# A change to a kernel

A Trainium2 kernel in raw Bass. Each change is traced through the code before it is run; then its result is given, and at the end why.

## The inputs

From the reference program:

~~~python
D_MODEL = 4096
BATCH = 1
SEQ = 256
DEPTH = 1
DEC_BATCH = 1
DEC_SEQ = 32
PAST_LEN = 128
CHUNK = 64
N_META = 16
EPS = 1e-6
V_HEAD = 128
QK_NOPE = 128
QK_ROPE = 64
Q_LORA = 1536
KV_LORA = 512
MLA_HEADS = (D_MODEL // 2) // V_HEAD
MLA_WIDTH = MLA_HEADS * V_HEAD
ATTN_SCALE = (QK_NOPE + QK_ROPE) ** -0.5
ROPE_THETA = 10000.0
Q_BLOCK = 128
ML_DV = 512
ML_DQK = 256
ML_HEADS = (D_MODEL // 2) // ML_DV
ML_WIDTH = ML_HEADS * ML_DV
ML_BLOCK = 16
D_MIX = MLA_WIDTH + ML_WIDTH
OFF_CQ = 0
OFF_CKV = OFF_CQ + Q_LORA
OFF_KPE = OFF_CKV + KV_LORA
OFF_MQ = OFF_KPE + QK_ROPE
OFF_MK = OFF_MQ + ML_HEADS * ML_DQK
OFF_MV = OFF_MK + ML_HEADS * ML_DQK
OFF_MO = OFF_MV + ML_WIDTH
OFF_MI = OFF_MO + ML_WIDTH
OFF_MF = OFF_MI + ML_HEADS
OFF_ZA = OFF_MF + ML_HEADS
OFF_ZB = OFF_ZA + MLA_WIDTH
IN_COLS = OFF_ZB + ML_WIDTH
kernel_name = 'hymba_mla_mlstm_streaming_step'
_drawn_inputs = setup_inputs
def setup_inputs(seed: int = 0) -> dict:
    key = jax.random.key(seed)
    ks = jax.random.split(key, 24)
    nrm = lambda k, shape, s=1.0: s * jax.random.normal(k, shape, jnp.float32)
    gain = lambda k, shape: 1.0 + 0.02 * jax.random.normal(k, shape, jnp.float32)
    return {
        'x_prompt': nrm(ks[0], (BATCH, SEQ, D_MODEL)),
        'x_sample': nrm(ks[1], (DEC_BATCH, DEC_SEQ, D_MODEL)),
        'cache_ckv': nrm(ks[2], (DEC_BATCH, PAST_LEN, KV_LORA)),
        'cache_kpe': nrm(ks[3], (DEC_BATCH, PAST_LEN, QK_ROPE)),
        'state_C': nrm(ks[4], (DEC_BATCH, ML_HEADS, ML_DQK, ML_DV), 0.1),
        'state_n': nrm(ks[5], (DEC_BATCH, ML_HEADS, ML_DQK), 0.5),
        'state_m': nrm(ks[6], (DEC_BATCH, ML_HEADS)),
        'meta_tokens': nrm(ks[7], (N_META, D_MODEL)),
        'norm_gain': gain(ks[8], (D_MODEL,)),
        'w_in': nrm(ks[9], (D_MODEL, IN_COLS), D_MODEL ** -0.5),
        'b_igate': nrm(ks[10], (ML_HEADS,), 0.1),
        'b_fgate': 3.0 + nrm(ks[11], (ML_HEADS,), 0.1),
        'q_a_norm': gain(ks[12], (Q_LORA,)),
        'w_q_up': nrm(ks[13], (Q_LORA, MLA_HEADS * (QK_NOPE + QK_ROPE)), Q_LORA ** -0.5),
        'q_nope_norm': gain(ks[14], (QK_NOPE,)),
        'q_rope_norm': gain(ks[15], (QK_ROPE,)),
        'kv_a_norm': gain(ks[16], (KV_LORA,)),
        'k_rope_norm': gain(ks[17], (QK_ROPE,)),
        'w_kv_up': nrm(ks[18], (KV_LORA, MLA_HEADS * (QK_NOPE + V_HEAD)), KV_LORA ** -0.5),
        'k_nope_norm': gain(ks[19], (QK_NOPE,)),
        'ml_out_norm': gain(ks[20], (ML_HEADS, ML_DV)),
        'w_out': nrm(ks[21], (D_MIX, D_MODEL), D_MIX ** -0.5),
    }
def setup_inputs(seed=0):
    import zlib
    import numpy as np
    out = dict(_drawn_inputs(seed))
    spreads = {}
    factors = {'q_a_norm': 8.0,
     'q_nope_norm': 8.0,
     'q_rope_norm': 8.0,
     'kv_a_norm': 2.787,
     'k_rope_norm': 2.83,
     'k_nope_norm': 8.0,
     'ml_out_norm': 8.0}
    for name, (base, spread) in spreads.items():
        noise = np.random.default_rng([zlib.crc32(name.encode()), seed]).standard_normal(out[name].shape)
        drawn = base * np.exp(spread * noise) if base else spread * noise
        out[name] = __import__('jax').numpy.asarray(drawn.astype(out[name].dtype))
    for name, factor in factors.items():
        out[name] = (out[name] * factor).astype(out[name].dtype)
    return out
~~~

## The kernel

This version passes the check below. Parts that the changes do not touch are left out, as marked.

~~~python
from contextlib import ExitStack
import concourse.bass as bass
import numpy as np
from concourse import mybir
D_MODEL = 4096
SEQ, DEC, PAST, N_META = 256, 32, 128, 16
KV_LORA, Q_LORA, ROPE = 512, 1536, 64
MLA_HEADS, NOPE, V_HEAD = 16, 128, 128
ML_HEADS, DQK, DV = 4, 256, 512
OFF_CQ = 0
OFF_CKV = OFF_CQ + Q_LORA
OFF_KPE = OFF_CKV + KV_LORA
# ... lines 13 to 23 left out
P = 128
NT = N_META + SEQ + DEC
NQ = SEQ + DEC
NKV = NT + PAST
C_SAMPLE = N_META + SEQ
KT = D_MODEL // P
KQ = Q_LORA // P
KC = KV_LORA // P
TOK = [(0, 128), (128, 128), (256, 48)]
TAIL = C_SAMPLE - 256
QT = [(0, 128), (128, 128), (256, 32)]
MQT = [(0, 112), (112, 128), (240, 48)]
MLW = [(0, 288), (288, 176), (464, 48)]
RAW_SLOTS = 4
HL_SLOTS = 4
AHEAD = HL_SLOTS - 1
X_ORDER = (2, 0, 1)
XH = (slice(0, D_MODEL // 2), slice(D_MODEL // 2, D_MODEL))
X_PARTS = 4
U_CQ = 0
U_CKV = U_CQ + 3 * KT
U_NAR = U_CKV + KT
NAR_UNITS = 8
U_PAIR = U_NAR + NAR_UNITS
PAIR_UNITS = KQ + KC
U_ML = U_PAIR + (MLA_HEADS // 2) * PAIR_UNITS
U_GATE = U_ML + ML_HEADS * 2 * KT
U_OUT = U_GATE + 12 * KT
PHASES = [
# ... lines 53 to 60 left out
    ("ml0qk", 1, (1, 1, 1, 1, 2, 4, 3, 3)),
    ("rows", 1, (0, 0, 0, 0, 1, 1, 1, 1)),
    ("ml0v", 1, (1, 1, 1, 1, 0, 0, 0, 0)),
    ("ml", 3, (2, 2, 2, 2, 4, 5, 6, 5)),
    ("gate0", 1, (1, 1, 1, 1, 4, 5, 6, 5)),
    ("gates", 5, (1, 1, 1, 1, 1, 1, 1, 1)),
    ("nout", 1, (1, 0, 0, 0, 0, 0, 0, 0)),
    ("gate11", 1, (0, 0, 0, 0, 1, 1, 1, 1)),
    ("out0", 1, (1, 1, 1, 1, 0, 0, 0, 0)),
    ("out", 7, (1, 1, 1, 1, 1, 1, 1, 0)),
    ("outlast", 1, (0, 0, 0, 0, 1, 1, 1, 0)),
]
def bank_base():
    base, total = {}, [0] * 8
    for name, times, uses in PHASES:
        base[name] = (list(total), uses)
        total = [t + times * u for t, u in zip(total, uses)]
    return base
BASE = bank_base()
def use(phase, bank, nth=0, i=0):
    before, uses = BASE[phase]
    return before[bank] + nth + i * uses[bank]
CONST_PARTS = [("ident", 128), ("blockones", 128), ("ones", 128), ("rot", 128), ("dup", 128),
# ... lines 84 to 93 left out
def shape_constants():
# ... lines 95 to 98 left out
    part("ident")[:] = np.eye(P, dtype=np.float32)
# ... lines 100 to 124 left out
def hymba_step(nc, x_prompt, x_sample, cache_ckv, cache_kpe, state_C, state_n, state_m, meta, norm_gain,
               w_in, b_ig, b_fg, q_a, w_qu, q_nope, q_rope, kv_a, k_rope, w_kvu, k_nope, ml_out, w_out,
               consts, mlmask,
               y_p, y_s, ckv_p, kpe_p, C_p, n_p, m_p, ckv_s, kpe_s, C_s, n_s, m_s):
# ... lines 129 to 132 left out
    with ctx:
        def keep(stack):
            return lambda name, shape, dt=f32: stack.enter_context(nc.sbuf_tensor(name, shape, dt))
        def sem(name):
            return ctx.enter_context(nc.semaphore(name))
        sb = keep(ctx)
        raw = sb("raw", [P, RAW_SLOTS, 1024])
        whi = sb("whi", [P, HL_SLOTS, 512], f32r)
        wlo = sb("wlo", [P, HL_SLOTS, 512], f32r)
# ... lines 142 to 146 left out
        attnT = sb("attnT", [P, MLA_HEADS, NQ])
# ... lines 148 to 150 left out
        ident, blockones, ones, rot, dup = c("ident"), c("blockones"), c("ones"), c("rot"), c("dup", 64)
# ... lines 152 to 164 left out
        cqhi = sb2("cqhi", [P, KQ, NQ], f32r)
        cqlo = sb2("cqlo", [P, KQ, NQ], f32r)
# ... lines 167 to 169 left out
        qn = sb2("qn", [P, 2, NQ])
        qp = sb2("qp", [P, NQ])
        kn = sb2("kn", [P, 2, NKV])
        vt = sb2("vt", [P, 4, 2 * V_HEAD])
        sqb = sb2("sqb", [P, 3 * NQ])
        rsb = sb2("rsb", [P, 3 * NQ])
# ... lines 176 to 201 left out
        hT = sb3("hT", [P, 16, NQ])
# ... lines 203 to 231 left out
        sg = sb3("sg", [P, 4, NQ])
        gt = sb3("gt", [P, 4, NQ])
        p3.close()
        p4 = ExitStack()
        keep(p4)("hT_", [P, 16, NQ])
        yT = keep(p4)("yT", [P, 4, NQ])
        ytok = keep(p4)("ytok", [P, 3, 512])
        xres = keep(p4)("xres", [P, 3, 512])
# ... lines 240 to 242 left out
        mhi = keep(p5)("mhi", [P, KT, NQ], f32r)
        keep(p5)("meta_gap", [P, KT * N_META])
        mlo = keep(p5)("mlo", [P, KT, NQ], f32r)
        p5.close()
        bank = [ctx.enter_context(nc.psum_tensor(f"bank{b}", [P, 512], f32)) for b in range(8)]
        full = [sem(f"bank{b}_full") for b in range(8)]
        free = [sem(f"bank{b}_free") for b in range(8)]
        raw_in = [sem(f"raw{s}_in") for s in range(RAW_SLOTS)]
        hi_done = sem("hi_done")
        lo_done = sem("lo_done")
        unit_used = sem("unit_used")
        const_in, grows_in, eps_set = sem("const_in"), sem("grows_in"), sem("eps_set")
        xrow_in = [sem(f"xrow{t}_in") for t in (0, "1_left", 2, "1_right")]
        xbias_d = sem("x_bias_done")
        xsq, xln, xrstd, xscaled, xhi_d = (sem(n) for n in ("x_squares", "x_ln", "x_rstd", "x_scaled", "x_hi"))
        cq_sq, cq_ssm, cq_rs, cq_n, cq_hi, cq_lo = (sem(n) for n in (
            "cq_squares", "cq_summed", "cq_rstd", "cq_normed", "cq_hi", "cq_lo"))
        ck_sq, ck_ssm, ck_rs, ck_n, ck_hi, ck_lo = (sem(n) for n in (
            "ckv_squares", "ckv_summed", "ckv_rstd", "ckv_normed", "ckv_hi", "ckv_lo"))
        cache_in = sem("cache_in")
        kp_sq, kp_rs, kp_c, kp_a, kp_n = (sem(n) for n in (
            "kpe_squares", "kpe_rstd", "kpe_cos", "kpe_added", "kpe_normed"))
        kp_st, kp_zero, kp_rows, ck_out, ck_tail_out, kp_out = (sem(n) for n in (
            "kpe_stored", "kpe_zeroed", "kpe_rows", "ckv_out", "ckv_tail_out", "kpe_out"))
        gsc_d = sem("scaled_gains")
        q_sq, q_rs, q_fin = (sem(n) for n in ("q_squares", "q_rstd", "q_normed"))
        k_sq, k_rs, k_fin = (sem(n) for n in ("k_squares", "k_rstd", "k_normed"))
        qp_c, qp_a, qp_fin = (sem(n) for n in ("qpe_cos", "qpe_added", "qpe_normed"))
        v_ev = sem("v_evict")
        mx, ex, pn, pt_d = (sem(n) for n in ("neg_max", "exp_done", "probs_normed", "probT_minor"))
        mask_in, gb_in = sem("mask_in"), sem("gate_bias_in")
        r_v, r_abs, r_e, r_l, r_c, r_em = (sem(n) for n in ("row_vec", "row_abs", "row_exp", "row_ln", "ccol_done", "emcol_done"))
        m_out = sem("m_out")
        mh_d, e_d, e_x, e_m, p_d = (sem(n) for n in ("Mh_done", "E_diff", "E_exp", "E_masked", "Pt_done"))
        nml_s, nml_d, wt_p, wt_d, wt_x, wt_m, wi_d, dec_d, kws_d = (sem(n) for n in (
            "nML_prompt", "nML_sample", "wtmp_prompt", "wtmp_sample", "wtmp_exp", "wtmp_masked", "wi_done",
            "decay_done", "kws_done"))
        qw_z, qw_d = sem("qw_zero"), sem("qw_done")
        C0_in, Cp_out, Cs_out = sem("C0_in"), sem("C_prompt_out"), sem("C_sample_out")
        den_d, dab_d, dmx_d, din_d = (sem(n) for n in ("den_copied", "den_abs", "den_max", "den_inv"))
        hsq_d, hln_d, hrs_d, hf_d = (sem(n) for n in ("h_squares", "h_ln", "h_rstd", "h_factor"))
# ... lines 284 to 290 stand in the diff
        w_kvu_t = w_kvu.rearrange("(k p) c -> p k c", p=P)
        w_out_t = w_out.rearrange("(k p) c -> p k c", p=P)
        w_qk_t = w_in[:, OFF_MQ:OFF_MV].rearrange("(k p) (s c) -> p k s c", p=P, s=2)
        block = ctx.enter_context(nc.Block())
        @block.sync
        def _(sp):
            def load(b, slot, dst, src):
                if not isinstance(b, int) or b >= RAW_SLOTS:
                    sp.wait_ge(lo_done, 2 * b - 2 * RAW_SLOTS + 2)
                sp.dma_start(dst, src).then_inc(raw_in[slot], 16)
            def group(b0, col, src=w_in_t, blocks=KT // 2, width=512, first=0):
                for n in range(first, blocks):
                    s = n % RAW_SLOTS
                    dst = raw[:, s, 0:2 * width].rearrange("p (k c) -> p k c", k=2)
                    load(b0 + n, s, dst, src[:, 2 * n:2 * n + 2, ds(col, width)])
# ... lines 306 to 308 left out
            with sp.Fori(1, 3) as i:
                group(i * (KT // 2), OFF_CQ + i * 512)
            group(U_CKV // 2, OFF_CKV)
            for n in range(NAR_UNITS // 2):
                b = U_NAR // 2 + n
                dst = raw[:, n % RAW_SLOTS, 0:8 * 72].rearrange("p (k c) -> p k c", k=8)
                load(b, n % RAW_SLOTS, dst[:, :, 0:ROPE], w_in_t[:, 8 * n:8 * n + 8, OFF_KPE:OFF_KPE + ROPE])
                load(b, n % RAW_SLOTS, dst[:, :, ROPE:72], w_in_t[:, 8 * n:8 * n + 8, OFF_MI:OFF_MI + 8])
            def pair(b0, n):
                for m in range(KQ // 2):
                    s = m % RAW_SLOTS
                    dst = raw[:, s, 0:768].rearrange("p (k c) -> p k c", k=2)
                    load(b0 + m, s, dst, w_qu_t[:, 2 * m:2 * m + 2, ds(n * 384, 384)])
                for m in range(KC // 2):
                    s = (KQ // 2 + m) % RAW_SLOTS
                    dst = raw[:, s, :].rearrange("p (k c) -> p k c", k=2)
                    load(b0 + KQ // 2 + m, s, dst, w_kvu_t[:, 2 * m:2 * m + 2, ds(n * 512, 512)])
            pair(U_PAIR // 2, 0)
            with sp.Fori(1, MLA_HEADS // 2) as n:
                pair(U_PAIR // 2 + n * (PAIR_UNITS // 2), n)
            def ml(b0, h):
                for n in range(KT // 2):
                    s = n % RAW_SLOTS
                    for q in range(2):
                        dst = raw[:, s, 512 * q:512 * q + 512].rearrange("p (s c) -> p s c", s=2)
                        load(b0 + n, s, dst, w_qk_t[:, 2 * n + q, :, ds(h * DQK, DQK)])
                group(b0 + KT // 2, OFF_MV + h * DV)
            with sp.Fori(0, ML_HEADS) as h:
# ... lines 337 to 341 left out
            for g, off in enumerate((OFF_ZA, OFF_MO, OFF_ZB)):
                with sp.Fori(0 if g else 1, 4) as i:
                    group(U_GATE // 2 + g * 2 * KT + i * (KT // 2), off + i * 512)
            with sp.Fori(0, 8) as i:
                group(U_OUT // 2 + i * (KT // 2), i * 512, w_out_t)
# ... lines 347 to 355 left out
        def landed(before, local, extra=0, dmas=1):
# ... lines 357 to 360 left out
        def parts(local, width):
            src, hi, lo = raw_unit(local, width), whi[:, local % HL_SLOTS, 0:width], wlo[:, local % HL_SLOTS, 0:width]
# ... lines 363 to 367 left out
        def steps(n, now, after, hooks=lambda k: None):
# ... lines 369 to 375 left out
        def _(act):
# ... lines 377 to 381 left out
            for half, t in enumerate((1, 3)):
                act.dma_start(xt[1][:, XH[half]], x_prompt[0, 112:240, XH[half]]).then_inc(xrow_in[t], 16)
            junk = attnT[:, :, :].rearrange("p a b -> p (a b)")
            def unit(u, local, t, width=512):
                if local % 2 == 0:
                    act.wait_ge(raw_in[(local // 2) % RAW_SLOTS], t)
                if not (isinstance(u, int) and u < HL_SLOTS):
                    act.wait_ge(unit_used, u - HL_SLOTS + 2)
                for src, hi, _ in parts(local, width):
# ... lines 391 to 393 left out
            for done, t in enumerate(X_ORDER):
# ... lines 395 to 406 left out
                else:
                    act.wait_ge(xrow_in[t], 32)
                    if done:
                        act.wait_ge(xsq, done)
                    nc.scalar.activation(junk[0:n, 0:D_MODEL], xt[t][0:n, :], ACT.Square,
                                         accum_out=xss[0:n, t:t + 1]).then_inc(xsq, 1)
                    act.wait_ge(xsq, done + 1)
                nc.scalar.activation(xrs[0:n, t:t + 1], xss[0:n, t:t + 1], ACT.Ln, scale=1.0 / D_MODEL,
                                     bias=(xbias if t == 1 else epsc)[0:n, :]).then_inc(xln, 1)
                act.wait_ge(xln, done + 1)
# ... lines 417 to 427 left out
            def cq_evict(i):
                for ct in (0, 2):
                    act.wait_ge(full[ct], use("cq", ct, 0, i) + 1)
                    nc.scalar.copy(cqraw[:, ds(i * 4 + ct, 1), :], bank[ct][:, 0:NQ]).then_inc(free[ct], 1)
# ... lines 432 to 461 left out
            def rstd(dst, src, scale, bank_no, used, done):
                act.wait_ge(full[bank_no], used + 1)
                nc.scalar.activation(dst, src, ACT.Ln, scale=scale, bias=epsc[:, :]).then_inc(free[bank_no], 1)
                act.wait_ge(free[bank_no], used + 1)
                nc.scalar.activation(dst, dst, ACT.Exp, scale=-0.5).then_inc(done, 1)
# ... lines 467 to 530 left out
            def attn_evict(phase, i, j, h):
                act.wait_ge(full[5], use(phase, 5, 2 + h, i) + 1)
                nc.scalar.copy(attnT[:, ds(2 * j + h, 1), :], bank[5][:, 0:NQ]).then_inc(free[5], 1)
# ... lines 534 to 656 left out
            def mix(t):
                src = attnT[:, t, :] if t < 16 else hT[:, t - 16, :]
                nc.scalar.copy(mhi[:, t, :], src).then_inc(mix_hi, 1)
            def mix_attention(k):
                if k == 0:
                    act.wait_ge(gm_d, 4 * 4)
                if 1 <= k <= 16:
                    act.wait_ge(unit_used, U_GATE + 11 * KT + (k - 1) + 2)
# ... lines 665 to 674 left out
            def y_evict(phase, i, g):
                for ct in (0, 2):
# ... lines 677 to 679 left out
                    nc.scalar.copy(yT[:, ct, :], bank[ct][:, 0:NQ]).then_inc(free[ct], 1)
# ... lines 681 to 687 left out
        def _(dve):
            tt, ts_, stt = nc.vector.tensor_tensor, nc.vector.tensor_scalar, nc.vector.scalar_tensor_tensor
            nc.vector.memset(epsc[:, :], EPS).then_inc(eps_set, 1)
            def unit(u, local, width=512):
# ... lines 692 to 694 left out
                ins.then_inc(lo_done, 1)
            for done, t in enumerate(X_ORDER):
                n = TOK[t][1]
                if done == 2:
# ... lines 699 to 701 left out
                    ts_(xbias[:, :], xss[:, 3:4], 1.0 / D_MODEL, EPS, ALU.mult, ALU.add).then_inc(xbias_d, 1)
                dve.wait_ge(xrstd, done + 1)
# ... lines 704 to 713 left out
            def cq_evict(i):
                for ct in (1, 3):
                    dve.wait_ge(full[ct], use("cq", ct, 0, i) + 1)
                    nc.vector.tensor_copy(cqraw[:, ds(i * 4 + ct, 1), :], bank[ct][:, 0:NQ]).then_inc(free[ct], 1)
# ... lines 718 to 769 left out
            def latent(k):
# ... lines 771 to 778 left out
                if k == 7:
                    dve.wait_ge(full[7], use("latent", 7, 1) + 1)
                    tt(rope2[:, :], bank[7][:, 0:NT], sinT, ALU.mult).then_inc(free[7], 1)
# ... lines 782 to 791 left out
            def q_evict(phase, i, n):
                for t in range(3):
                    dve.wait_ge(full[t], use(phase, t, 0, i) + 1)
                    dst = qn[:, t, :] if t < 2 else qp[:, :]
                    nc.vector.tensor_copy(dst, bank[t][:, 0:NQ]).then_inc(free[t], 1)
            def q_norm(phase, i, n):
# ... lines 798 to 801 left out
                tt(rope2[:, 0:NQ], bank[7][:, 0:NQ], sinT[:, N_META:NT], ALU.mult).then_inc(free[7], 1)
                stt(rope1[:, 0:NQ], qp[:, :], gsc[:, 1:2], cosT[:, N_META:NT], ALU.mult, ALU.mult).then_inc(qp_c, 1)
# ... lines 804 to 885 left out
            def row_hooks(k):
                if k == 3:
                    dve.wait_ge(gb_in, 48)
                    dve.wait_ge(full[4], use("rows", 4) + 1)
                    ts_(R["ig"][:, 0:NT], bank[4][0:ML_HEADS, 0:NT], gate_b[:, 0:1], None, ALU.add).then_inc(free[4], 1)
                    dve.wait_ge(full[5], use("rows", 5) + 1)
                    ts_(R["xf"][:, 0:NT], bank[5][0:ML_HEADS, 0:NT], gate_b[:, 1:2], None, ALU.add).then_inc(free[5], 1)
                    nc.vector.memset(R["crow"][:, :], 0.0).then_inc(r_v, 1)
                if k == 5:
# ... lines 895 to 899 left out
                    scan(R["bsum"], R["lf"], 0, C_SAMPLE, 0.0, (ALU.add, ALU.add), R["crow"]).then_inc(r_v, 1)
                    scan(R["bsum"], R["lf"], C_SAMPLE, NT, 0.0, (ALU.add, ALU.add), R["crow"]).then_inc(r_v, 1)
                if k == 6:
                    dve.wait_ge(r_v, 4)
                    tt(R["crow"][:, 0:NT], R["ig"][:, 0:NT], R["bsum"][:, 0:NT], ALU.subtract).then_inc(r_v, 1)
# ... lines 905 to 909 left out
                if k == 7:
                    dve.wait_ge(r_v, 8)
                    tt(R["mrow"][:, 0:NT], R["bsum"][:, 0:NT], R["Mrow"][:, 0:NT], ALU.add).then_inc(r_v, 1)
# ... lines 913 to 925 left out
            def mlstm(phase, i, h):
                first = isinstance(h, int) and h == 0
                def hooks(k):
                    if k == 0:
                        dve.wait_ge(free[6], use("rows", 6) + 1)
                        ts_(Mh[:, :], R["Mrow"][:, :], ident[0:ML_HEADS, ds(h, 1)], None, ALU.mult).then_inc(mh_d, 1)
                    if k == 3:
# ... lines 933 to 937 left out
                        ts_(wtmp[:, 0:3], ccol[:, :, ds(h, 1)].rearrange("p t a -> p (t a)"), nML[:, 0:1], 0.0,
                            ALU.add, ALU.min).then_inc(wt_p, 1)
                        ts_(wtmp[:, 3:4], ccol[:, 2, ds(h, 1)], nML[:, 1:2], 0.0, ALU.add, ALU.min).then_inc(wt_d, 1)
# ... lines 941 to 944 left out
                    if k == 5:
                        dve.wait_ge(wt_x, h + 1)
                        tt(wtmp[:, :], wtmp[:, :], c("rowmask"), ALU.mult).then_inc(wt_m, 1)
# ... lines 948 to 956 left out
                        for d in range(2):
                            tt(qw[:, d, TAIL:48], mqT[:, d, C_SAMPLE:NT], wi[:, :], ALU.mult).then_inc(qw_d, 1)
                    if k == 7:
                        dve.wait_ge(full[5], use(phase, 5, 0, i) + 1)
                        dve.wait_ge(e_m, 2 * h + 2)
                        tt(Pt[:, 0:464], bank[5][:, 0:464], E[:, 0:464], ALU.mult).then_inc(p_d, 1)
                        tt(Pt[0:48, 464:512], bank[5][0:48, 464:512], E[0:48, 464:512], ALU.mult).then_inc(free[5], 1)
                        dve.wait_ge(full[4], use(phase, 4, 1, i) + 1)
                        nc.vector.tensor_copy(vtok[0:48, 2, :], bank[4][0:48, :]).then_inc(free[4], 1)
                    if k == 14:
# ... lines 967 to 973 left out
                        tt(dinv[:, :], dinv[:, :], emcol[:, :, ds(h, 1)].rearrange("p t a -> p (t a)"),
# ... lines 975 to 977 left out
                    if k == 19:
                        dve.wait_ge(hrs_d, h + 1)
                        tt(hfac[:, :], dinv[:, :], hss[:, :], ALU.mult).then_inc(hf_d, 1)
                        dve.wait_ge(hf_d, h + 1)
                        for t, (_, n) in enumerate(MQT):
# ... lines 983 to 985 left out
                    if k == 24:
                        for e in range(4):
                            b = 4 + e
                            dve.wait_ge(full[b], use(phase, b, (3, 2, 3, 3)[e], i) + 1)
                            ts_(hT[:, ds(4 * h + e, 1), :], bank[b][:, 0:NQ], G[:, ds(G_MLO + 4 * h + e, 1)], None,
                                ALU.mult).then_inc(free[b], 1)
                    if k == 30:
                        dve.wait_ge(C0_in, 16 * (h + 1))
                        dve.wait_ge(dec_d, h + 1)
                        for d in range(2):
                            b = 5 + d
                            dve.wait_ge(full[b], use(phase, b, 4 + d, i) + 1)
                            stt(Cout[:, 2 + d, :], C0[:, d, :], decay[:, :], bank[b][:, :], ALU.mult, ALU.add)\
# ... lines 999 to 1001 left out
                        stt(ncol[:, ds(8 + 2 * h, 2)], G[:, ds(G_N0 + 2 * h, 2)], decay[:, :], bank[7][:, 2:4],
                            ALU.mult, ALU.add).then_inc(free[7], 1)
                return hooks
            with dve.Fori(0, 3) as h:
# ... lines 1006 to 1012 left out
            def silu(phase, i, g, b0=0):
                for ct in range(4):
                    dve.wait_ge(sg_d, 4 * g + ct + 1)
                    tt(gt[:, ct, :], bank[b0 + ct][:, 0:NQ], sg[:, ct, :], ALU.mult).then_inc(free[b0 + ct], 1)
            steps(KT, big_units(U_GATE), big_units(U_GATE + KT), mlstm("gate0", 0, 3))
            silu("gate0", 0, 0)
            with dve.Fori(0, 5) as g:
# ... lines 1020 to 1024 left out
            def mix(t):
                dve.wait_ge(mix_hi, t + 1)
                src = attnT[:, t, :] if t < 16 else hT[:, t - 16, :]
                tt(mlo[:, t, :], src, mhi[:, t, :].bitcast(f32), ALU.subtract).then_inc(mix_lo, 1)
# ... lines 1029 to 1034 left out
            steps(KT, big_units(U_GATE + 11 * KT), big_units(U_OUT), last_gate)
            silu("gate11", 0, 11, 4)
            steps(KT, big_units(U_OUT), big_units(U_OUT + KT), lambda k: mix(16 + k) if k < 16 else None)
            def y_evict(phase, i, g):
                for ct in (1, 3):
# ... lines 1040 to 1042 left out
                    nc.vector.tensor_copy(yT[:, ct, :], bank[ct][:, 0:NQ]).then_inc(free[ct], 1)
            def add_rows(phase, i, g):
                for t, (_, n) in enumerate(QT):
                    b = 4 + t
                    dve.wait_ge(full[b], use(phase, b, 0, i) + 1)
                    tt(ytok[0:n, t, :], bank[b][0:n, :], xres[0:n, t, :], ALU.add).then_inc(free[b], 1)
            y_evict("out0", 0, 0)
            def out_hooks(g):
                def hooks(k):
                    if k == 4:
                        dve.wait_ge(xres_in, g * 48 + 48)
                        add_rows("out", g, g)
                return hooks
            with dve.Fori(0, 6) as g:
                steps(KT, big_units(U_OUT + KT + g * KT), big_units(U_OUT + 2 * KT + g * KT), out_hooks(g))
                y_evict("out", g, g + 1)
                dve.wait_ge(y_out, g * 48 + 48)
            steps(KT, big_units(U_OUT + 7 * KT), None, out_hooks(6))
# ... lines 1061 to 1067 stand in the diff
            def mm3(out, w_hi, w_lo, m_hi, m_lo, start, stop, opens=False, **kw):
                ins = mm(out, w_hi, m_hi, start=start, stop=False, **kw)
                if opens:
                    ins.then_inc(unit_used, 1)
                mm(out, w_hi, m_lo, start=False, stop=False, **kw)
                return mm(out, w_lo, m_hi, start=False, stop=stop, **kw)
            def apart():
                pe.sem_inc(passed_pe, 1)
            def fill(phase, b, nth=0, i=0):
                before = use(phase, b, nth, i)
                if not (isinstance(before, int) and before == 0):
                    pe.wait_ge(free[b], before)
            pe.wait_ge(const_in, 16)
            pe.wait_ge(grows_in, 16 * 11)
            tr(bank[4][:, 0:G_ROWS], Grows[:, :], ident[0:G_ROWS, 0:G_ROWS]).then_inc(full[4], 1)
            def x_tile(k):
                b = 4 + k % 4
                fill("x", b, k // 4)
                for t, (c0, n) in enumerate(TOK):
                    if t == 0 and k % (KT // X_PARTS) == 0:
                        pe.wait_ge(xscaled, 3 + k // (KT // X_PARTS))
                    ins = tr(bank[b][:, c0:c0 + n], xt[t][0:n, k * P:(k + 1) * P], ident[0:n, 0:n])
                ins.then_inc(full[b], 1)
            def group(u, phase, nth, i, c0, hooks=lambda k: None, a_hi=xhi, a_lo=xlo, ready=None, x_ready=False,
                      queries=0, b0=0):
                n = NT - c0
                for k in range(KT):
                    pe.wait_ge(lo_done, u + k + 1)
# ... lines 1096 to 1099 left out
                    for ct in range(4):
                        if k == 0:
                            fill(phase, b0 + ct, nth, i)
                        s = slice(ct * P, ct * P + P)
                        skip = N_META if ct < queries else 0
                        mc = slice(0, NQ) if a_hi is mhi else slice(c0 + skip, NT)
                        ins = mm3(bank[b0 + ct][:, skip:n], whi[:, k % HL_SLOTS, s], wlo[:, k % HL_SLOTS, s],
# ... lines 1107 to 1109 left out
                    if k < KT - 1:
                        ins.then_inc(unit_used, 1)
# ... lines 1112 to 1115 left out
            with pe.Fori(1, 3) as i:
                group(i * KT, "cq", 0, i, N_META)
            def cq_squares(k):
                if 2 <= k < 2 + KQ:
                    t = k - 2
                    if t == 0:
                        fill("ckv", 4)
                    pe.wait_ge(cq_sq, t + 1)
                    ins = mm(bank[4][:, 0:NQ], ones, sq3[:, t % 3, :], start=t == 0, stop=t == KQ - 1)
                    ins.then_inc(full[4] if t == KQ - 1 else cq_ssm, 1)
            group(U_CKV, "ckv", 0, 0, 0, cq_squares)
            for k in range(NAR_UNITS):
                pe.wait_ge(lo_done, U_NAR + k + 1)
                if k == 0:
                    fill("narrow", 0)
                for q in range(4):
                    s = slice(72 * q, 72 * q + 72)
                    kk = 4 * k + q
                    ins = mm3(bank[0][0:72, 0:NT], whi[:, k % HL_SLOTS, s], wlo[:, k % HL_SLOTS, s],
                              xhi[:, kk, :], xlo[:, kk, :], kk == 0, kk == KT - 1, kk == 0)
                ins.then_inc(full[0] if k == NAR_UNITS - 1 else unit_used, 1)
                if k == 2:
                    fill("latent", 5)
# ... lines 1139 to 1142 left out
                if k == 4:
                    pe.wait_ge(cache_in, 48)
                    fill("latent", 4)
                    for t in range(KC):
                        ins = tr(bank[4][:, t * P:t * P + P], cacher[:, t * P:t * P + P], ident)
                    ins.then_inc(full[4], 1)
                    fill("latent", 7)
                    tr(bank[7][:, 0:P], cacher[:, 512:640], ident).then_inc(full[7], 1)
            def q_units(n, phase, i, hooks):
                for k in range(KQ):
                    pe.wait_ge(lo_done, U_PAIR + n * PAIR_UNITS + k + 1)
                    if isinstance(n, int):
                        pe.wait_ge(cq_lo, k + 1)
                    for t in range(3):
                        if k == 0:
                            fill(phase, t, 0, i)
                        def cols(w):
                            return w[:, k % HL_SLOTS, P * t:P * t + P]
                        ins = mm3(bank[t][:, 0:NQ], cols(whi), cols(wlo), cqhi[:, k, :], cqlo[:, k, :],
# ... lines 1162 to 1164 left out
                    if k < KQ - 1:
                        ins.then_inc(unit_used, 1)
                    hooks(k)
            def kv_units(n, phase, i, hooks):
                for k in range(KC):
                    slot = (KQ + k) % HL_SLOTS
                    pe.wait_ge(lo_done, U_PAIR + n * PAIR_UNITS + KQ + k + 1)
                    last = k == KC - 1
                    for h, b in ((0, 3), (1, 0)):
                        if k == 0:
                            fill(phase, b, (0, 1)[h], i)
                        s = slice(256 * h, 256 * h + P)
                        ins = mm3(bank[b][:, 0:NKV], whi[:, slot, s], wlo[:, slot, s], ckhi[:, k, :], cklo[:, k, :],
# ... lines 1178 to 1182 left out
                    for t, c0 in enumerate((0, P, 2 * P, NT)):
                        m = P
                        b, half = 1 + t // 2, t % 2
# ... lines 1186 to 1188 left out
                        cs = slice(c0, c0 + m)
# ... lines 1190 to 1195 left out
                    if not last:
                        ins.then_inc(unit_used, 1)
                    hooks(KQ + k)
            def q_squares(phase, i, n):
# ... lines 1200 to 1208 left out
                mm(bank[7][:, 0:NQ], rotq[:, :], qp[:, :], start=True, stop=True).then_inc(full[7], 1)
# ... lines 1210 to 1268 left out
            def transposes(phase, i, j, h):
# ... lines 1270 to 1273 left out
                tr(bank[6][:, 384:416], prob[0:DEC, 480:608], ident[0:DEC, 0:DEC]).then_inc(full[6], 1)
# ... lines 1275 to 1278 left out
                tr(bank[7][0:48, 288:320], prob[0:DEC, 432:480], ident[0:DEC, 0:DEC]).then_inc(full[7], 1)
# ... lines 1280 to 1336 left out
            def mlstm(phase, i, h):
                blocks = [slice(at, at + w) for at, w in MLW]
                def hooks(k):
                    if k == 1:
# ... lines 1341 to 1345 left out
                        fill(phase, 6, 0, i)
                        for t in range(2):
                            for d in range(2):
                                ins = tr(bank[6][:, 256 * t + P * d:256 * t + P * d + P],
                                         mkT[:, d, TOK[t][0]:TOK[t][0] + P], ident)
                        ins.then_inc(full[6], 1)
                        fill(phase, 7, 0, i)
                        apart()
                        for d in range(2):
                            ins = tr(bank[7][0:48, P * d:P * d + P], mkT[:, d, 256:NT], ident)
                        ins.then_inc(full[7], 1)
                    if k == 3:
                        fill(phase, 5, 0, i)
                        for t, (c0, n) in enumerate(TOK):
# ... lines 1360 to 1363 left out
                    if k == 6:
                        for t, b, nth in ((0, 6, 1), (1, 7, 1), (2, 4, 1)):
                            c0, n = TOK[t]
                            fill(phase, b, nth, i)
                            apart()
                            for e in range(4):
                                ins = tr(bank[b][0:n, P * e:P * e + P], mvT[:, e, c0:c0 + n], ident)
                            ins.then_inc(full[b], 1)
                    if k == 12:
# ... lines 1373 to 1379 left out
                        for q, (q0, m) in enumerate(MQT):
                            b = 5 + q
                            fill(phase, b, (1, 2, 2)[q], i)
                            for t in range(q + 1):
                                at = MLW[t][0] + q0 - (NQ - MLW[t][1])
# ... lines 1385 to 1391 left out
                        fill(phase, 4, 2, i)
                        for q, (q0, m) in enumerate(MQT):
                            m = P if q == 0 else m
                            for t in range(q + 1):
                                at = MLW[t][0] + q0 - (NQ - MLW[t][1])
# ... lines 1397 to 1404 left out
                    if k == 22:
                        for q in range(3):
                            pe.wait_ge(free[5 + q], use(phase, 5 + q, (1, 2, 2)[q], i) + 1)
                        for e in range(4):
                            b = 4 + e
                            fill(phase, b, (3, 2, 3, 3)[e], i)
                            for q, (q0, m) in enumerate(MQT):
                                ins = tr(bank[b][:, q0:q0 + m], hn[0:m, q, P * e:P * e + P], ident[0:m, 0:m])
                            ins.then_inc(full[b], 1)
                    if k == 25:
                        pe.wait_ge(kws_d, 2 * h + 2)
                        for d in range(2):
                            b = 5 + d
                            fill(phase, b, 3 + d, i)
# ... lines 1419 to 1423 left out
                    if k == 28:
                        for d in range(2):
                            b = 5 + d
                            fill(phase, b, 4 + d, i)
                            mm(bank[b][:, :], kws[0:48, 3, P * d:P * d + P], vtok[0:48, 2, :], start=True, stop=True)\
                                .then_inc(full[b], 1)
                        fill(phase, 7, 4, i)
# ... lines 1431 to 1443 left out
            with pe.Fori(0, 3) as h:
# ... lines 1445 to 1447 left out
            with pe.Fori(0, 5) as g:
                group(U_GATE + KT + g * (2 * KT), "gates", 0, g, N_META, b0=4)
                group(U_GATE + 2 * KT + g * (2 * KT), "gates", 0, g, N_META)
            def normalisers(k):
                if k == 4:
                    pe.wait_ge(free[7], use("gates", 7))
                    fill("nout", 0)
                    tr(bank[0][0:16, 0:P], ncol[:, :], ident).then_inc(full[0], 1)
            group(U_GATE + 11 * KT, "gate11", 0, 0, N_META, normalisers, b0=4)
            group(U_OUT, "out0", 0, 0, N_META, a_hi=mhi, a_lo=mlo, ready=mix_lo)
            def y_rows(phase, i):
                for b in range(4):
                    pe.wait_ge(free[b], use(phase, b, 0, i) if phase == "out" else use("outlast", b))
                for t, (q0, m) in enumerate(QT):
                    b = 4 + t
                    fill(phase, b, 0, i)
# ... lines 1464 to 1473 stand in the diff
            def apart():
                pool.sem_inc(passed_pool, 1)
            def rows_of(v, n):
                return v.rearrange("(r c) -> r c", c=P) if n > 1 else v.rearrange("(a c) -> a c", a=1)
            pool.dma_start(Grows[G_X:G_X + 32, :], rows_of(norm_gain, 32)).then_inc(grows_in, 16)
            pool.dma_start(Grows[G_QA:G_QA + 12, :], rows_of(q_a, 12)).then_inc(grows_in, 16)
            pool.dma_start(Grows[G_KVA:G_KVA + 4, :], rows_of(kv_a, 4)).then_inc(grows_in, 16)
            pool.dma_start(Grows[G_MLO:G_MLO + 16, :], ml_out.rearrange("h (r c) -> (h r) c", c=P)).then_inc(grows_in, 16)
            pool.dma_start(Grows[G_QN:G_QN + 1, :], rows_of(q_nope, 1)).then_inc(grows_in, 16)
            pool.dma_start(Grows[G_KN:G_KN + 1, :], rows_of(k_nope, 1)).then_inc(grows_in, 16)
            for half in range(2):
                s = slice(64 * half, 64 * half + 64)
# ... lines 1486 to 1499 left out
            for t in range(KQ):
                if t >= 3:
                    pool.wait_ge(cq_ssm, t - 2)
                tt(sq3[:, t % 3, :], cqraw[:, t, :], cqraw[:, t, :], ALU.mult).then_inc(cq_sq, 1)
# ... lines 1504 to 1506 left out
            for t in range(KC):
                if t >= 2:
                    pool.wait_ge(ck_ssm, t - 1)
                tt(sq2[:, t % 2, 0:NT], ckvf[:, t, :], ckvf[:, t, :], ALU.mult).then_inc(ck_sq, 1)
            pool.wait_ge(free[6], use("latent", 6) + 1)
            pool.wait_ge(full[5], use("latent", 5) + 1)
            tt(sqk0, kpr, kpr, ALU.mult).then_inc(kp_sq, 1)
            pool.wait_ge(kp_c, 1)
            pool.wait_ge(free[7], use("latent", 7, 1) + 1)
            tt(rope1[:, :], rope1[:, :], rope2[:, :], ALU.add).then_inc(kp_a, 1)
            pool.wait_ge(kp_a, 1)
            pool.wait_ge(kp_rs, 1)
            tt(kpe_n, rope1[:, :], rs2[:, 1, 0:NT], ALU.mult).then_inc(kp_n, 1)
            def q_square(phase, i, n):
                for t in range(3):
                    pool.wait_ge(free[t], use(phase, t, 0, i) + 1)
                    src = qn[:, t, :] if t < 2 else qp[:, :]
                    tt(sq3[:, t, :], src, src, ALU.mult).then_inc(q_sq, 1)
            def k_square(phase, i, n):
                for t, b in ((0, 3), (1, 0)):
# ... lines 1527 to 1529 left out
                    tt(sq2[:, t, :], kn[:, t, :], kn[:, t, :], ALU.mult).then_inc(k_sq, 1)
            def q_turn(phase, i, n):
                pool.wait_ge(qp_c, n + 1)
                pool.wait_ge(free[7], use(phase, 7, 0 if phase == "bulk0" else 3, i) + 1)
                tt(rope1[:, 0:NQ], rope1[:, 0:NQ], rope2[:, 0:NQ], ALU.add).then_inc(qp_a, 1)
                pool.wait_ge(qp_a, n + 1)
                pool.wait_ge(q_rs, 3 * n + 3)
                tt(qp[:, :], rope1[:, 0:NQ], rs3[:, 2, :], ALU.mult).then_inc(qp_fin, 1)
# ... lines 1538 to 1557 left out
            with pool.Fori(0, 7) as j:
# ... lines 1559 to 1571 left out
            def mlstm(phase, i, h):
# ... lines 1573 to 1576 left out
                tt(E[:, 0:464], E[:, 0:464], mask[:, 0:464], ALU.mult).then_inc(e_m, 1)
                tt(E[0:48, 464:512], E[0:48, 464:512], mask[0:48, 464:512], ALU.mult).then_inc(e_m, 1)
# ... lines 1579 to 1583 left out
            with pool.Fori(0, 3) as h:
# ... lines 1585 to 1588 left out
            def apply(phase, i, dst, at, src, b0=0):
                for ct in range(4):
                    pool.wait_ge(free[b0 + ct], use(phase, b0 + ct, 0, i) + 1)
                    tt(dst[:, ds(at + ct, 1), :], dst[:, ds(at + ct, 1), :], src[:, ct:ct + 1, :], ALU.mult)\
# ... lines 1593 to 1608 left out
            def fetch_x(g):
                cs = ds(g * 512, 512)
                pool.dma_start(xres[:, 0, :], x_prompt[0, 0:128, cs]).then_inc(xres_in, 16)
                pool.dma_start(xres[:, 1, :], x_prompt[0, 128:256, cs]).then_inc(xres_in, 16)
                pool.dma_start(xres[0:DEC, 2, :], x_sample[0, :, cs]).then_inc(xres_in, 16)
            def store_y(phase, i, g):
                cs = ds(g * 512, 512)
                for t, dst in enumerate((y_p[0, 0:128, cs], y_p[0, 128:256, cs], y_s[0, :, cs])):
                    pool.wait_ge(free[4 + t], use(phase, 4 + t, 0, i) + 1)
                    apart()
                    pool.dma_start(dst, ytok[0:QT[t][1], t, :]).then_inc(y_out, 16)
            pool.wait_ge(n_out, 32)
            fetch_x(0)
            with pool.Fori(0, 7) as g:
                store_y("out", g, g)
                fetch_x(g + 1)
            store_y("outlast", 0, 7)
            pool.wait_ge(y_out, 8 * 48)
            pool.wait_ge(Cp_out, 4 * 16)
            pool.wait_ge(Cs_out, 4 * 16)
            pool.wait_ge(m_out, 32)
            pool.wait_ge(ck_out, 32)
            pool.wait_ge(ck_tail_out, 32)
            pool.wait_ge(kp_out, 4 * 16)
_INS = ["x_prompt", "x_sample", "cache_ckv", "cache_kpe", "state_C", "state_n", "state_m", "meta_tokens",
        "norm_gain", "w_in", "b_igate", "b_fgate", "q_a_norm", "w_q_up", "q_nope_norm", "q_rope_norm",
        "kv_a_norm", "k_rope_norm", "w_kv_up", "k_nope_norm", "ml_out_norm", "w_out"]
_OUTS = [(1, SEQ, D_MODEL), (1, DEC, D_MODEL), (1, N_META + SEQ, KV_LORA), (1, N_META + SEQ, ROPE),
         (1, ML_HEADS, DQK, DV), (1, ML_HEADS, DQK), (1, ML_HEADS), (1, DEC, KV_LORA), (1, DEC, ROPE),
         (1, ML_HEADS, DQK, DV), (1, ML_HEADS, DQK), (1, ML_HEADS)]
def kernel(**inputs):
# ... lines 1640 to 1649 left out
    for i, shape in enumerate(_OUTS):
# ... lines 1651 to 1654 left out
~~~

## The check

Each version is built for the chip and then run in the instruction-level simulator with its race detector on. The run must end, and the outputs must be finite and agree with the reference within bounds. A version can fail by a data race, a semaphore race, a deadlock, NaN or inf, wrong values, a read of memory that it has not written, or a refusal by the build. The simulator fills memory that was never written with NaN and refuses most reads of bytes that still belong to an earlier tile.

## Change 1, to the kernel above

~~~diff
--- before.py
+++ after.py
@@ -284,7 +284,7 @@
         n_d, n_out = sem("n_prompt_done"), sem("n_out")
         sg_d, gm_d = sem("sigmoid_done"), sem("gate_applied")
         mix_hi, mix_lo = sem("mix_hi"), sem("mix_lo")
-        xres_in, y_out = sem("xres_in"), sem("y_out")
+        xres_in, y_out, half_y, ytok_left = sem("xres_in"), sem("y_out"), sem("y_left_rows"), sem("ytok_left")
         passed_pe, passed_pool = sem("passed_pe"), sem("passed_pool")
         w_in_t = w_in.rearrange("(k p) c -> p k c", p=P)
         w_qu_t = w_qu.rearrange("(k p) c -> p k c", p=P)
@@ -1061,7 +1061,13 @@
             y_evict("out", 6, 7)
             dve.wait_ge(y_out, 7 * 48)
             dve.wait_ge(xres_in, 8 * 48)
-            add_rows("outlast", 0, 7)
+            for t, (_, n) in enumerate(QT):
+                dve.wait_ge(half_y, t + 1)
+                tt(ytok[0:n, t, 0:256], bank[4 + t][0:n, 0:256], xres[0:n, t, 0:256], ALU.add).then_inc(ytok_left, 1)
+            for t, (_, n) in enumerate(QT):
+                b = 4 + t
+                dve.wait_ge(full[b], use("outlast", b) + 1)
+                tt(ytok[0:n, t, 256:512], bank[b][0:n, 256:512], xres[0:n, t, 256:512], ALU.add).then_inc(free[b], 1)
         @block.tensor
         def _(pe):
             mm, tr = nc.tensor.matmul, nc.tensor.transpose
@@ -1464,10 +1470,43 @@
                     for ct in range(4):
                         ins = tr(bank[b][0:m, ct * P:ct * P + P], yT[:, ct, q0:q0 + m], ident)
                     ins.then_inc(full[b], 1)
-            with pe.Fori(0, 7) as g:
+            def y_block(ct):
+                pe.wait_ge(free[ct], use("outlast", ct))
+                for t, (q0, m) in enumerate(QT):
+                    b = 4 + t
+                    if ct == 0:
+                        fill("outlast", b)
+                    ins = tr(bank[b][0:m, ct * P:ct * P + P], yT[:, ct, q0:q0 + m], ident)
+                    if ct % 2:
+                        ins.then_inc(full[b] if ct == 3 else half_y, 1)
+            def last_group(u):
+                for k in range(KT - HL_SLOTS):
+                    pe.wait_ge(lo_done, u + k + 1)
+                    for ct in range(4):
+                        if k == 0:
+                            fill("out", ct, 0, 6)
+                        s = slice(ct * P, ct * P + P)
+                        ins = mm3(bank[ct][:, 0:NQ], whi[:, k % HL_SLOTS, s], wlo[:, k % HL_SLOTS, s],
+                                  mhi[:, k, :], mlo[:, k, :], k == 0, False, k == 0 and ct == 0)
+                    ins.then_inc(unit_used, 1)
+                    if k == 2:
+                        y_rows("out", 6)
+                for ct in range(4):
+                    s = slice(ct * P, ct * P + P)
+                    for k in range(KT - HL_SLOTS, KT):
+                        if ct == 0:
+                            pe.wait_ge(lo_done, u + k + 1)
+                        ins = mm3(bank[ct][:, 0:NQ], whi[:, k % HL_SLOTS, s], wlo[:, k % HL_SLOTS, s],
+                                  mhi[:, k, :], mlo[:, k, :], False, k == KT - 1)
+                    ins.then_inc(full[ct], 1)
+                    if ct >= 2:
+                        y_block(ct - 2)
+            with pe.Fori(0, 6) as g:
                 group(U_OUT + KT + g * KT, "out", 0, g, N_META,
                       lambda k: y_rows("out", g) if k == 2 else None, a_hi=mhi, a_lo=mlo)
-            y_rows("outlast", 0)
+            last_group(U_OUT + 7 * KT)
+            y_block(2)
+            y_block(3)
         @block.gpsimd
         def _(pool):
             tt, ts_ = nc.gpsimd.tensor_tensor, nc.gpsimd.tensor_scalar
~~~

### Trace

1. The hunks, in order.
- Hunk 1 adds two semaphores, `half_y` and `ytok_left`.
- Hunk 2 (vector) replaces `add_rows("outlast", 0, 7)` with two loops over `QT`. The first reads columns 0:256 of banks 4, 5 and 6 after `half_y`, writes `ytok[..., 0:256]` and increments `ytok_left`. The second reads columns 256:512 after `full[b]` and increments `free[b]`.
- Hunk 3 (tensor) adds `y_block(ct)`, which writes columns `ct*128:ct*128+128` of banks 4 to 6, and `last_group(u)`, which reorders the last four units by `ct`. The `pe.Fori` drops from 7 to 6 trips, and `y_rows("outlast", 0)` becomes `y_block(2)` and `y_block(3)`.

2. Question: does the tensor side still count `unit_used` correctly? With u = U_OUT + 7*KT, `opens` is true once, at k = 0, ct = 0, which gives +1 and reaches u+1. The first loop covers k = 0..27 and adds 1 each, reaching u+29. The producer of unit u+31 waits for `u - HL_SLOTS + 2` in its own numbering, which is u+31-4+2 = u+29. Unit u+28 waits for u+26, met when k = 24 finishes. No later unit exists, so the three increments no longer made have no waiter among the printed lines. Counts and slots hold: units 28..31 occupy slots 0..3 together and none is overwritten.

3. Question: do the last units read their weights before they are written? For ct = 0, `pe.wait_ge(lo_done, u + k + 1)` runs for k = 28..31. For ct = 1..3 the same queue has already passed those waits. Vector's `steps(KT, big_units(U_OUT + 7 * KT), None, out_hooks(6))` still supplies the units, and the supply of unit 31 needs only u+29. No cycle arises here.

4. Accumulation: each of banks 0..3 gets start at k = 0 and stop at k = 31, with k in order within its bank. Splitting by ct changes only the interleaving between banks. The Trainium skill's PSUM page ties `first_mm` to one bank and its quadrants, so bank 1 opening does not clear bank 0. The sums are unchanged.

5. Phase counts for "outlast" are (0,0,0,0,1,1,1,0). `full[4..6]` gets one increment each at ct = 3, and `free[4..6]` one each in the second vector loop. `full[0..3]` gets one each inside `last_group`, filling the seventh "out" trip. `y_rows("out", 6)` at k = 2 comes after the `fill("out", ct, 0, 6)` waits, as its trip did inside `group`. The counts agree.

6. Question: can `y_block(0)` deadlock? It runs after the ct = 2 increment of `full[2]` and waits `free[0]` at `use("outlast", 0)`, seven past the start of "out". Scalar frees bank 0 after `full[0]`, which was incremented before. Then `fill("outlast", 4)` waits for `add_rows("out", 6, 6)`, done by vector in `out_hooks(6)` at k == 4; its `full` comes from `y_rows` at k = 2. `y_block(1)` waits `free[1]`, which vector gives right after `full[1]`. `y_block(3)` waits `free[3]`, given by vector in `y_evict("out", 6, 7)` before any `half_y` wait. No cycle is found. Some scalar `y_evict` lines are left out, so any extra waits there cannot be read.

7. `half_y` has one incrementing engine: tensor, at ct = 1 for t = 0, 1, 2, giving 1, 2, 3. Vector waits 1, 2, 3 in the same order, and each value can be reached by one increment only. No semaphore race is seen. `ytok_left` rises to 3, and no printed line waits on it; all three of its increments and its creation are in the diff.

8. Question: what keeps tensor out of bank 4 while vector reads its left half? The tensor order at the end, with real values:
- `full[3]` is incremented;
- `y_block(1)` waits `free[1]`, then writes bank 4 columns 128:256 (`half_y` = 1), bank 5 (2), bank 6 (3);
- `y_block(2)` waits `free[2]`, then writes bank 4 columns 256:384, bank 5, bank 6;
- `y_block(3)` waits `free[3]`, then writes bank 4 columns 384:512, bank 5, bank 6, incrementing `full[4..6]`.

The vector order:
- `y_evict` copies banks 1 and 3 and increments `free[3]`;
- it waits `y_out` at 7*48 and `xres_in` at 8*48;
- it waits `half_y` at 1, then reads `bank[4][0:128, 0:256]`; then bank 5 at 2, bank 6 at 3.

9. The waits between these two streams, taken one at a time. `half_y` orders `y_block(1)` before the left read. `free[3]` orders vector's eviction of bank 3 before `y_block(3)`, but that eviction comes before the left reads on vector's queue, so it releases tensor without holding it behind them. `free[2]` comes from scalar. `fill("outlast", b)` runs only at ct == 0. `full[b]` orders only the right-half reads after `y_block(3)`. Nothing printed makes tensor wait for a left read; `ytok_left`, the semaphore that records it, is not awaited.

10. Are disjoint columns a defence? The left read covers 0:256 and the writes cover 256:512, so no byte is shared. But `bank[4]` is [P, 512] fp32, exactly one 2 KiB bank, and both accesses use partitions 0..127 (bank 6: 0..31). The Trainium skill, "PSUM — Partial Sum Buffer", says that a TensorE write and a VectorE read on the same bank and quadrant at once raise `PSUM_COLLISION`, disjoint columns included, and that the hardware does not stall. So the pair is an unordered bank conflict. Timing makes it near as well: once `free[3]` rises, tensor starts `y_block(3)` on bank 4 while vector proceeds to the left read of bank 4, with the y and x waits possibly already met.

11. The remaining places, briefly. `store_y("outlast", 0, 7)` waits `free[4 + t]`, raised by the right-half add, which follows the left-half add on vector's FIFO queue. `xres` for t = 0..2 is covered by `xres_in` at 8*48, and `ytok` reuse by `y_out` at 7*48. The operands stay legal: one PSUM input and one SBUF input per vector instruction. `tr` with `ident` keeps the shapes that `y_rows` uses.

12. Weighing: counts, slots, accumulation and waits close without a deadlock. One fault remains: tensor's `y_block(2)` and `y_block(3)` writes into banks 4, 5 and 6 are unordered against vector's left-half reads of those banks. The lack of order holds on every schedule, so a race detector that works by bank should report it. The doubt left is whether disjoint columns of a bank are judged a conflict. The forecast is a data race of the PSUM bank kind.

Verdict before the run: it fails with a data race (chance of passing: 9 in 100).

### Result

The version failed with a data race.

~~~text
PsumBankConflict: PSUM bank conflict (core 0): DVE READ(bank4) and the earlier PE WRITE(bank4) both use PSUM bank 4, partitions 0-31, and nothing orders them: the earlier instruction is PE instruction #14816 and engine DVE is only synchronized with PE instructions through #14813.
Prior Instruction I-14517 :  PE Matmult wait:S[bank2_free]>=42 out=[dt.float32@bank4_set+256:[[512, 128], [1, 128]]] in=[dt.float32@con_set:[[1444, 128], [1, 128]], dt.float32@yT_set+576:[[1152, 128], [1, 128]]] start_tensor_calc=True stop_tensor_calc=True is_transpose=True tile_size=(128, 128) tile_position=(0, 0) 
Current Instruction I-6736 : DVE TensorTensor wait:S[y_left_rows]>=1 out=[dt.float32@ytok_set:[[1536, 128], [1, 256]]] in=[dt.float32@bank4_set:[[512, 128], [1, 256]], dt.float32@xres_set:[[1536, 128], [1, 256]]] op=AluOpType.add  update:S[ytok_left]++1
~~~

## Trying a fix

Step 9 found it: I-14517, which waits `bank2_free` and writes bank 4 from column 256, is `y_block(2)`; I-6736 is vector's left read. PE #14816 lies past #14813. Before that write, tensor must await each bank's `ytok_left`; this covers `y_block(3)` too.

~~~diff
--- before.py
+++ after.py
@@ -1477,4 +1477,6 @@
                     if ct == 0:
                         fill("outlast", b)
+                    elif ct == 2:
+                        pe.wait_ge(ytok_left, t + 1)
                     ins = tr(bank[b][0:m, ct * P:ct * P + P], yT[:, ct, q0:q0 + m], ident)
                     if ct % 2:
~~~

Each write of `y_block(2)` now follows the left read of its bank, and `y_block(3)` follows in tensor order. Vector's increments reach 1, 2, 3 in that order. The left reads need `full[3]` and `half_y`, both raised before the new waits, plus stores and loads of the earlier group, so no cycle appears. The remaining risk is a second fault in the reordered group or in left-out eviction lines. Chance of passing: 90 in 100.

The patched version passed the check.

The run confirms that the wait on `ytok_left` closes the reported race and that no second fault shows; the patched version was not run on a chip. The patch cures the fault. It gives up the overlap of `y_block(3)` with the left reads, which themselves wait for `y_out` and `xres_in`. `y_block(2)` may still write one bank while vector does the left read of a later bank. The loads that `xres_in` at `8 * 48` counts include the last group's own, `fetch_x(g + 1)` at g = 6, not only those of the earlier group; pool issues it after the stores of `store_y("out", 6, 6)`, which need only the adds of the earlier group, so there is still no cycle. The early left halves and the reordered last units stay. No other printed place needs the same wait.

## Why change 1 failed

The rule that decides the case is in the Trainium skill's PSUM page: a tensor write and a vector read of one bank and quadrant must be ordered, disjoint columns included.

Before the change, `add_rows` waited for `full[b]`, given after all four column blocks, so no write to that bank was left outstanding.

On a chip, an overlap would raise `PSUM_COLLISION` and can return wrong data (this kernel was not run on a chip).

The trace in hindsight. The forecast was right. Steps 9 and 10 decided it, and both hold. The message names the `y_block(2)` write, the first of the two blocks that step 12 lists; step 10's timing remark used `y_block(3)`. Step 2's counts recompute: 1 + 28 gives u+29, which unit u+31 needs. The result settles step 12's doubt, since columns 256:384 against 0:256 were judged a conflict. Step 6 left scalar's `y_evict` open as a left-out line; the patched version ended without a deadlock.

To carry over. When a change lets one engine read part of a PSUM bank early, check that every later access by another engine to that bank and quadrant is ordered after the read. Disjoint columns do not protect it, and a semaphore that records the read orders nothing until tensor, or an engine that tensor then waits for, waits on it.
